# A change to a kernel

A Trainium2 kernel in raw Bass. Each change is traced through the code before it is run; then its result is given, and at the end why.

## The inputs

From the reference program:

~~~python
D_MODEL = 1024
BATCH = 1
SEQ = 1024
DEPTH = 1
DEC_BATCH = 8
DEC_SEQ = 1
PAST_LEN = 8192
PAGE_SIZE = 128
MIX_W = D_MODEL // 2
CHUNK = 128
A_GROUPS = 4
CONV_B = 3
POOL_WINDOWS = (2, 4, 8, 16)
POOL_CTX = 15
CONV_D = 31
N_BRANCH = 4
N_GROUPS_MOE = 4
EXPERTS_PER_GROUP = 8
N_EXPERTS = N_GROUPS_MOE * EXPERTS_PER_GROUP
TOP_K = 2
D_EXPERT = D_MODEL // 4
MOE_BLOCK = 128
EPS = 1e-6
D_IN = 2 * MIX_W + 3 * MIX_W + MIX_W + 2 * MIX_W + N_BRANCH * D_MODEL
SPLITS = (MIX_W, 2 * MIX_W, 3 * MIX_W, 4 * MIX_W, 5 * MIX_W, 6 * MIX_W, 7 * MIX_W, 8 * MIX_W)
kernel_name = 'hybrid_gmlp_conv_pool_conformer_hmoe_step'
~~~

The reference program's inputs, by name, type and shape:

~~~text
x_prompt: float32 [1, 1024, 1024]
x_sample: float32 [8, 1, 1024]
state_conv_b: float32 [1, 8, 2, 512]
state_pool: float32 [1, 8, 15, 512]
state_conv_d: float32 [1, 8, 30, 512]
c_prompt: float32 [1, 1024]
c_sample: float32 [8, 1024]
w_mod: float32 [1, 1024, 6144]
b_mod: float32 [1, 6144]
norm1_g: float32 [1, 1024]
norm2_g: float32 [1, 1024]
w_in: float32 [1, 1024, 8192]
a_ln_g: float32 [1, 512]
a_ln_b: float32 [1, 512]
a_ws: float32 [1, 4, 128, 128]
a_bs: float32 [1, 4, 128]
conv_b_w: float32 [1, 3, 512]
pool_w: float32 [1, 4, 128, 128]
pool_scale: float32 [1, 512]
conv_d_w: float32 [1, 31, 512]
conv_d_b: float32 [1, 512]
d_ln_g: float32 [1, 512]
d_ln_b: float32 [1, 512]
w_branch: float32 [1, 4, 512, 1024]
w_out: float32 [1, 1024, 1024]
w_rg: float32 [1, 1024, 4]
b_rg: float32 [1, 4]
w_re: float32 [1, 1024, 32]
b_re: float32 [1, 32]
w_eg: float32 [1, 32, 1024, 256]
w_eu: float32 [1, 32, 1024, 256]
w_ed: float32 [1, 32, 256, 1024]
final_g: float32 [1024]
~~~

## The kernel

This version passes the check below. Parts that the changes do not touch are left out, as marked.

~~~python
from contextlib import ExitStack
import numpy as np
import concourse.bass as bass
from concourse import mybir
F32 = mybir.dt.float32
F32R = mybir.dt.float32r
I32 = mybir.dt.int32
U32 = mybir.dt.uint32
ALU = mybir.AluOpType
ACT = mybir.ActivationFunctionType
AXX = mybir.AxisListType.X
P = 128
# ... lines 13 to 26 left out
TILES = LP // P + 1
NE = 32
NG = 4
FE = 256
BLOCKS = 50
MIN_BLOCKS = 18
NPAIR = 24
GUW = KD * 2 * FE
WB = 4
# ... lines 36 to 39 left out
MIX_PAIRS = {"D": 4, "A": 2, "B": 6, "C": 2}
# ... lines 41 to 45 left out
def columns():
    at, where = 0, {}
    for name, n in (("ident", P), ("ones", P), ("cT", KD * 32),
                    ("cbw", 3 * KW), ("cdw", KW * CD), ("cdb", KW), ("dlg", KW), ("dlb", KW), ("pscale", KW),
                    ("ws00", KW), ("bs00", KW), ("st_b", KW * NS * 2), ("poolw", KW * P), ("inv", KW * PC),
                    ("modT", 16 * NV), ("psums", KW * NS), ("dsums", KW * NS), ("stats", 16),
                    ("tail_b", KW * 10), ("tail_p", KW * 23), ("smp", 2 * NS)):
        where[name] = (at, at + n)
        at += n
    return where, at
COLS, SMALL = columns()
LOADED = COLS["modT"][0]
def early_columns():
    at, where = 0, {}
    for name, n in (("wv", KD * W), ("st_d", KW * NS * (CD - 1)), ("st_p", KW * NS * PC), ("alg", W),
                    ("alb", W), ("aws", KW * P), ("abs", KW * P), ("vs", W)):
        where[name] = (at, at + n)
        at += n
    return where, at
ECOLS, EARLY = early_columns()
# ... lines 66 to 72 stand in the diff
    return where, at
R3, R3W = routing_columns()
BE = 150
class Steps:
    def __init__(self, eng, sem):
        self.eng, self.sem, self.n = eng, sem, 0
    def link(self, ins):
        ins.then_inc(self.sem, 1)
        self.n = self.n + 1
        self.eng.wait_ge(self.sem, self.n)
    def loop(self, i, first, per):
        self.base, self.first, self.per = self.n, first, per
        self.n = (i - first) * per + self.base
    def done(self, turns):
        self.n = self.base + turns * self.per
def evacuated(q):
    n = (6 if q % 2 == 0 else 4) + q // 2
    if q >= Q0["C"]:
        n += min(2, (q - Q0["C"]) // 2)
# ... lines 92 to 94 left out
def build(nc, A, O):
    ctx = ExitStack()
    with ctx:
        def sem(name):
            return ctx.enter_context(nc.semaphore(name))
        def tensor(name, shape, dtype=F32, where=ctx):
            return where.enter_context(nc.sbuf_tensor(name, shape, dtype))
        sm = tensor("sm", [P, SMALL])
        wts = tensor("wts", [P, 2, TILES])
        slots = tensor("slots", [P, 2 * TILES], I32)
        block_e = tensor("block_e", [P, BLOCKS + 2], I32)
        table = tensor("table", [P, BLOCKS], I32)
        with ExitStack() as c3:
            we = tensor("we", [P, WB, EW], F32, c3)
# ... lines 109 to 130 left out
        y_hi, y_lo, xt, h2, turn, MK, rt, ri, r3 = area(
            "area_y", 2 * KW * T, [("y_hi", [P, KW * T], F32R), ("y_lo", [P, KW * T], F32R)],
            [("xt", [P, 2, D], F32), ("h2", [P, 2, D], F32), ("turn", [P, 2 * D], F32),
             ("MK", [P, 3, TILES * NE], F32), ("rt", [P, 160], F32), ("ri", [P, 16], U32), ("r3", [P, R3W], F32)])
# ... lines 135 to 138 left out
        G, m_hi, in_place, in_block = area(
            "area_G", KW * GLW + KW * T, [("G", [P, KW * GLW + KW * T], F32)], [("m_hi", [P, KD, T], F32R)],
            [("in_place", [P, 2 * TILES, P], F32R), ("in_block", [P, 2 * TILES, BLOCKS], F32R)])
        S = tensor("S", [P, 3 * SW])
        zeros = tensor("zeros", [P, 512])
        m, m_lo = area("area_m", KD * T, [("m", [P, KD * T], F32)], [("m_lo", [P, KD, T], F32R)])
        ps = ctx.enter_context(nc.psum_tensor("ps", [P, 8, 512], F32))
# ... lines 146 to 153 left out
        cmp_ = turn[:, 0:BLOCKS * NE]
# ... lines 155 to 157 left out
        ident, ones = c("ident"), c("ones")
        cT = c("cT").rearrange("p (k v) -> p k v", k=KD)
        modT = c("modT").rearrange("p (n v) -> p n v", n=16)
        mod_rows = [S[:, at:at + 512] for at in (SW, SW + 512, 2 * SW + 512)]
# ... lines 162 to 174 left out
        slab = [mem[:, at:at + SLAB] for mem, at in [(h_area[:, j // 4, :], j % 4 * SLAB) for j in range(8)]
# ... lines 176 to 245 left out
        dve_step = sem("dve_step")
# ... lines 247 to 254 left out
        rows_s_in = sem("rows_s_in")
        r3_in = sem("r3_in")
        rows_in = sem("rows_in")
        xt_in = [sem("xt_in0"), sem("xt_in1")]
        o_prod = sem("o_prod")
        o_read = sem("o_read")
        x1_done = sem("x1_done")
        x1_out = [sem("x1_out0"), sem("x1_out1")]
        x1_sq = sem("x1_sq")
        x1_var = sem("x1_var")
        x1_rstd = sem("x1_rstd")
        h2_done = sem("h2_done")
        h2_out = [sem("h2_out0"), sem("h2_out1")]
        h2_turned = sem("h2_turned")
        h2T_done = sem("h2T_done")
        logit_prod = sem("logit_prod")
        logit_read = sem("logit_read")
        gexp_in, gexp_done = sem("gexp_in"), sem("gexp_done")
# ... lines 273 to 279 stand in the diff
        table_done = sem("table_done")
        idx_done = sem("idx_done")
        xg_in = [sem("xg_in0"), sem("xg_in1")]
        we_in = [sem("we_in%d" % j) for j in range(WB)]
        wd_in = [sem("wd_in%d" % j) for j in range(WB)]
        turned, xgT_done, gu_prod, silu_done, hm_done = (sem(n) for n in ("turned", "xgT_done", "gu_prod", "silu_done", "hm_done"))
        hm_turned, hmT_done, y_prod, y_copied = (sem(n) for n in ("hm_turned", "hmT_done", "y_prod", "y_copied"))
        y_out = [sem("y_out0"), sem("y_out1")]
        gathers = sem("gathers")
        fg_in = sem("fg_in")
        g2_in = sem("g2_in")
        y12_in = [sem("y12_in%d" % j) for j in range(TILES)]
        x1_in = [sem("x1_in%d" % j) for j in range(YB)]
        y1_scaled = sem("y1_scaled")
        c_sq_in, c_sq = sem("c_sq_in"), sem("c_sq")
        c_var, c_rstd = sem("c_var"), sem("c_rstd")
        c_normed, c_done = sem("c_normed"), sem("c_done")
        out_st = [sem("out_st%d" % j) for j in range(YB)]
# ... lines 298 to 301 left out
        yd = nc.dram_tensor("y_scratch", (BLOCKS * P, D), F32).ap()
        def tile_rows(t):
            return (t * P, P) if t < TILES - 1 else (LP, NS)
        def r(name):
            a, b = R3[name]
            return r3[:, a:b]
        def send(sp, t):
            at, n = tile_rows(t)
            sp.wait_ge(c_done, t + 1)
            sp.dma_start(O["y"][at:at + n, :], x1[0:n, t % YB, :]).then_inc(out_st[t % YB], 16)
        def load_x1(sp, t):
            at, n = tile_rows(t)
            sp.dma_start(x1[0:n, t % YB, :], x1d[at:at + n, :]).then_inc(x1_in[t % YB], 16)
        def load_rows(sp, dst, dst_s, vec, done):
            by_vector = modd.rearrange("s (j v) n -> s v j n", v=32)
            halves = slice(2 * (vec % 2), 2 * (vec % 2) + 2)
# ... lines 318 to 324 left out
        block = ctx.enter_context(nc.Block())
        @block.sync
        def _(sp):
# ... lines 328 to 356 left out
            pair, gpair = 0, 0
            for name in ("D", "A", "gA", "B", "gB", "C", "gC", "gD"):
                n = MIX_PAIRS.get(name, KD)
                src, at = (A["w_mix"], pair) if name in MIX_PAIRS else (A["w_gate"], gpair)
                q0 = Q0[name]
                width = src.shape[2]
                with sp.Fori(1 if name == "D" else 0, n) as i:
                    sp.wait_ge(hi_done, q0 + 2 * i)
                    sp.wait_ge(lo_done, q0 + 2 * i)
                    sp.dma_start(rawf[:, 0:width], src[bass.ds(at + i, 1)].rearrange("o p n -> (o p) n")
# ... lines 367 to 371 left out
                if name in MIX_PAIRS:
                    pair += n
# ... lines 374 to 390 left out
            def load_x(t):
                at, n = tile_rows(t)
                sp.dma_start(xt[0:n, t % 2, :], A["x_tok"][at:at + n, :]).then_inc(xt_in[t % 2], 16)
# ... lines 394 to 406 left out
            sp.dma_start(r3[:, :], A["routing"]).then_inc(r3_in, 16)
            sp.wait_ge(wo_lo_done[0], KD // 2)
            sp.wait_ge(wo_lo_done[1], KD // 2)
            sp.wait_ge(m_lo_done, KD)
            for j, vec in enumerate(vectors):
                load_rows(sp, None, rows_s[0:NS, j, :], vec, rows_s_in)
            for t in range(TILES):
                at, n = tile_rows(t)
                sp.wait_ge(x1_done, t + 1)
                sp.dma_start(x1d[at:at + n, :], xt[0:n, t % 2, :]).then_inc(x1_out[t % 2], 16)
                sp.wait_ge(h2_done, t + 1)
                sp.dma_start(h2d[at:at + n, :], h2[0:n, t % 2, :]).then_inc(h2_out[t % 2], 16)
                if t + 2 < TILES:
                    sp.wait_ge(x1_out[t % 2], 16 * (t // 2 + 1))
                    n2 = tile_rows(t + 2)[1]
                    sp.dma_start(xt[0:n2, t % 2, :], A["x_tok"][(t + 2) * P:(t + 2) * P + n2, :]
                                 ).then_inc(xt_in[t % 2], 16)
            sp.wait_ge(blocks_done, 1)
            sp.wait_ge(rank_prod, 1)
            sp.wait_ge(x1_out[0], 16 * 5)
# ... lines 427 to 433 stand in the diff
                    sp.wait_ge(gu_prod, b - 3)
                sp.dma_start(we[:, place, 0:GUW], A["w_exp"][bass.ds(ex, 1), :, 0:GUW].rearrange("o p n -> (o p) n")
                             ).then_inc(we_in[place], 16)
                if wait:
                    sp.wait_ge(y_prod, b - 3)
                sp.dma_start(we[:, place, GUW:], A["w_exp"][bass.ds(ex, 1), :, GUW:].rearrange("o p n -> (o p) n")
                             ).then_inc(wd_in[place], 16)
            for b in range(WB):
                if b == 2:
# ... lines 443 to 448 stand in the diff
                        for s in range(2):
                            load_experts(4 * j + 4 + 2 * pair + s, 2 * pair + s, True)
            sp.wait_ge(y_zero, 16 * 2 * (BLOCKS - MIN_BLOCKS))
            load_rows(sp, g2r[:, 0, :], g2r[0:NS, 1, :], 3, g2_in)
            sp.dma_start(fg[:, :], A["final_g"]).then_inc(fg_in, 16)
            for t in range(YB):
                load_x1(sp, t)
            for t in range(TILES):
                send(sp, t)
                if t >= 1 and t + YB - 1 < TILES:
                    sp.wait_ge(out_st[t - 1], 16)
                    load_x1(sp, t + YB - 1)
            for j in range(YB):
                sp.wait_ge(out_st[j], 16 * (2 if j + YB < TILES else 1))
            sp.wait_ge(stored, 16 * 7)
        @block.tensor
        def _(pe):
            pe.wait_ge(small_in, 16)
# ... lines 467 to 473 left out
            for j in range(8):
                mod_slab(j)
                if j == 2:
                    pe.wait_ge(sq_added, KD - 1)
                    for t in range(TILES):
                        at, n = tile_rows(t)
                        mmi = pe.matmul(ps[0:n, 0, t:t + 1], sbf(2, at, n), ones[:, 0:1], start=True, stop=True)
                    mmi.then_inc(sq_prod, 1)
                if j == 3:
                    pe.wait_ge(rstd_ready, 1)
                    for t in range(TILES):
                        at, n = tile_rows(t)
                        mmi = pe.matmul(ps[:, 3 + t // 4, (t % 4) * P:(t % 4) * P + n], st[0:n, t:t + 1].to_broadcast([n, P]),
                                        ident[0:n, 0:n], start=True, stop=True)
                    mmi.then_inc(rstd_row, 1)
            pe.wait_ge(mod_ready, 1)
            for n in range(4):
                mmi = pe.transpose(ps[:, 7, n * P:(n + 1) * P], mod_rows[0][:, n * P:(n + 1) * P], ident)
            mmi.then_inc(mod_turned, 1)
            for t in range(TILES):
                at, n = tile_rows(t)
# ... lines 495 to 498 left out
                for k in range(KD):
# ... lines 500 to 502 left out
                    for x, (l, w) in enumerate(((h_hi, wvh), (h_hi, wvl), (h_lo, wvh))):
                        mmi = pe.matmul(ps[0:n, 3 * (t % 2), :], l[:, k, at:at + n], w[:, k, :],
# ... lines 505 to 533 left out
            for g in range(KW):
# ... lines 535 to 541 left out
                pe.matmul(ps[:, 3 * s, 400:400 + NS], e("vs")[0:NS, g * P:(g + 1) * P], ident[0:NS, 0:NS],
# ... lines 543 to 582 left out
            def project(t):
                at, n = tile_rows(t)
# ... lines 585 to 589 left out
                for k in range(KD):
# ... lines 591 to 593 left out
                    for x, (l, w) in enumerate(((m_hi, wo_hi), (m_hi, wo_lo), (m_lo, wo_hi))):
                        for a in range(2):
                            mmi = pe.matmul(ps[0:n, b + a, :], l[:, k, at:at + n], w[:, k, a * 512:(a + 1) * 512],
                                            start=(k == 0 and x == 0), stop=(k == KD - 1 and x == 2))
                mmi.then_inc(o_prod, 1)
            def turn_h2(t):
                at, n = tile_rows(t)
# ... lines 601 to 603 left out
                for k in range(KD):
                    mmi = pe.transpose(ps[:, 4 + k // 4, (k % 4) * P:(k % 4) * P + n],
                                       h2[0:n, t % 2, k * P:(k + 1) * P], ident[0:n, 0:n])
                mmi.then_inc(h2_turned, 1)
            def logits(t):
                at, n = tile_rows(t)
# ... lines 610 to 614 left out
                for k in range(KD):
                    mmi = pe.matmul(ps[0:n, 6, 0:36], h2T[:, k, 0:n], r("wr").rearrange("p (k n) -> p k n", k=KD)[:, k, :],
                                    start=(k == 0), stop=(k == KD - 1))
                mmi.then_inc(logit_prod, 1)
            MS = MK[:, 2, :].rearrange("p (t e) -> p t e", t=TILES)
            def ranks(t):
                pe.wait_ge(mask_done, min(t + 1, TILES))
                for u in range(min(t + 1, TILES)):
                    mmi = pe.matmul(ps[:, 7, t * NE:(t + 1) * NE], r("tri") if u == t else ones, MS[:, u, :],
                                    start=(u == 0), stop=(u == min(t, TILES - 1)))
                return mmi
            for t in range(TILES + 2):
                if t < TILES:
                    project(t)
                if t > 1:
                    logits(t - 2)
                if 0 < t <= TILES:
                    turn_h2(t - 1)
                if t > 2:
# ... lines 634 to 649 stand in the diff
                b = 2 * i + s
                pe.wait_ge(xg_in[s], 16 * (i + 1))
                if not first:
                    pe.wait_ge(xgT_done, b)
                for k in range(KD):
                    mmi = pe.transpose(ps[:, k // 4, (k % 4) * P:(k % 4 + 1) * P], xg[:, s, k * P:(k + 1) * P], ident)
                mmi.then_inc(turned, 1)
            def turn_hidden(b):
                pe.wait_ge(hm_done, b + 1)
                for f in range(2):
                    mmi = pe.transpose(ps[:, 4, f * P:(f + 1) * P], hm[:, f * P:(f + 1) * P], ident)
                mmi.then_inc(hm_turned, 1)
            def gate_up(b, s, place, loads):
                pe.wait_ge(we_in[place], 16 * loads)
                pe.wait_ge(xgT_done, b + 1)
                wv = we[:, place, 0:KD * 2 * FE].rearrange("p (k n) -> p k n", k=KD)
                for k in range(KD):
                    mmi = pe.matmul(ps[:, 2 + s, :], xgT[:, s, k, :], wv[:, k, :], start=(k == 0), stop=(k == KD - 1))
                mmi.then_inc(gu_prod, 1)
            def down(b, place, loaded, first=False):
                pe.wait_ge(wd_in[place], loaded)
# ... lines 671 to 673 left out
                wv = we[:, place, KD * 2 * FE:].rearrange("p (f n) -> p f n", f=2)
# ... lines 675 to 686 left out
            with pe.Fori(0, NPAIR // 2) as j:
                for p in range(2):
                    i = 2 * j + 1 + p
                    with pe.If(i < rest + 1):
                        for s in range(2):
                            b, place = 4 * j + 2 + 2 * p + s, (2 + 2 * p + s) % WB
                            turn(i + s, 1 - s)
                            turn_hidden(b - 1)
                            gate_up(b, s, place, j + 1 + p)
                            down(b - 1, (place - 1) % WB, 16 * j + 16 + 16 * (p if s else 0))
            turn_hidden(2 * rest + 1)
            with pe.If(odd > 0):
                down(2 * rest + 1, 1, 8 * rest + 16)
            with pe.If(odd < 1):
                down(2 * rest + 1, 3, 8 * rest + 8)
        @block.scalar
        def _(act):
# ... lines 704 to 712 left out
            for a in range(2):
                half = slice(a * KD * W // 2, (a + 1) * KD * W // 2)
# ... lines 715 to 764 left out
            def gates(name):
                q0 = Q0[name]
                def pair(i, more=True):
# ... lines 768 to 775 left out
                if name != "gD":
                    with act.Fori(0, KD) as i:
                        pair(i)
                    return
                pair(0)
                with act.Fori(1, KD - 1) as i:
                    pair(i)
                    merged_hi(i - 1)
                pair(KD - 1, False)
# ... lines 785 to 825 left out
            def normalise(t):
                n, s = tile_rows(t)[1], t % 2
                act.wait_ge(x1_done, t + 1)
                act.activation(sq[0:n, :], xt[0:n, s, :], ACT.Square, accum_out=rt[0:n, 140:141]).then_inc(x1_sq, 1)
                act.wait_ge(x1_var, t + 1)
                act.activation(rt[0:n, 141:142], rt[0:n, 141:142], ACT.Sqrt).then_inc(x1_rstd, 1)
            def h2_columns(t):
                n = tile_rows(t)[1]
                act.wait_ge(h2_turned, t + 1)
                if t:
                    act.wait_ge(logit_prod, t)
                act.activation(h2T[:, :, 0:n].rearrange("p (a k) n -> p a k n", a=2),
                               ps[:, 4:6, :].rearrange("p a (k n) -> p a k n", k=4)[:, :, :, 0:n], ACT.Copy
                               ).then_inc(h2T_done, 1)
            def exponentials(t):
                n = tile_rows(t)[1]
                act.wait_ge(gexp_in, t + 1)
                act.activation(rt[0:n, 60:64], rt[0:n, 0:4], ACT.Exp, bias=rt[0:n, 142:143],
                               accum_out=rt[0:n, 143:144]).then_inc(gexp_done, 1)
                act.wait_ge(eexp_in, t + 1)
                act.activation(rt[0:n, 145:146], rt[0:n, 144:145], ACT.Exp).then_inc(eexp_done, 1)
            for t in range(TILES + 2):
                if t < TILES:
                    normalise(t)
                if 0 < t <= TILES:
                    h2_columns(t - 1)
# ... lines 852 to 858 stand in the diff
                act.wait_ge(turned, b + 1)
                if used:
                    act.wait_ge(gu_prod, b - 1)
                act.activation(xgT[:, s, :, :].rearrange("p (a k) n -> p a (k n)", a=2), ps[:, 0:2, :], ACT.Copy
                               ).then_inc(xgT_done, 1)
            def silu(b, s, used=True):
                act.wait_ge(gu_prod, b + 1)
                if used:
                    act.wait_ge(hm_done, b)
                act.activation(sg[:, :], ps[:, 2 + s, 0:FE], ACT.Silu).then_inc(silu_done, 1)
            def store(b, s):
                act.wait_ge(y_copied, b + 1)
                act.dma_start(yd[bass.ds(b * P, P), :], yb[:, s, :]).then_inc(y_out[s], 16)
            columns_out(0, 0, False)
            columns_out(1, 1, False)
            silu(0, 0, False)
            columns_out(2, 0)
            silu(1, 1)
            store(0, 0)
            with act.Fori(1, NPAIR) as i:
                with act.If(i < rest + 1):
# ... lines 880 to 883 left out
            store(2 * rest + 1, 1)
            act.wait_ge(y_out[0], 16 * rest + 16)
            act.wait_ge(y_out[1], 16 * rest + 16)
# ... lines 887 to 907 left out
        @block.gpsimd
        def _(pool):
            pool.memset(zeros[:, :], 0.0).then_inc(zeros_ready, 1)
            for a in range(2):
                half = slice(a * KD * W // 2, (a + 1) * KD * W // 2)
# ... lines 913 to 921 left out
            pool.affine_select(out=aws, in_=aws, compare_op=ALU.is_ge, fill=0.0, base=0,
                               pattern=[[0, KW], [1, P]], channel_multiplier=-1).then_inc(masked, 1)
            def split_lo(pr, s, wait=True):
                pool.wait_ge(raw_in, 16 * (pr + 1))
                pool.wait_ge(hi_done, 2 * pr + s + 1)
                if wait:
                    pool.wait_ge(grp, 2 * pr + s - 1)
                pool.tensor_tensor(w_lo[:, s, :, :].rearrange("p k n -> p (k n)"), raw[:, s, :],
                                   w_hi[:, s, :, :].rearrange("p k n -> p (k n)").bitcast(F32), ALU.subtract
                                   ).then_inc(lo_done, 1)
            pool.wait_ge(mod_ready, 3)
            split_lo(0, 0, False)
            split_lo(0, 1, False)
            with pool.Fori(1, N_GROUPS // 2) as i:
                for s in range(2):
                    split_lo(i, s)
            for k in range(0, KD, 2):
                pool.wait_ge(wo_hi_done, k + 1)
# ... lines 940 to 949 stand in the diff
                    pool.wait_ge(turned, b - 1)
                pool.tensor_copy(idx[:, s:s + 1], table[:, bass.ds(b, 1)]).then_inc(idx_done, 1)
                pool.wait_ge(idx_done, b + 1)
                pool.sem_inc(gathers, 1)
                pool.indirect_dma_start(
                    xg[:, s, :], None, h2d, bass.IndirectOffsetOnAxis(ap=idx[:, s:s + 1].bitcast(U32), axis=0)
                ).then_inc(xg_in[s], 16)
# ... lines 957 to 962 stand in the diff
                    gather(i + 1, 0)
            pool.wait_ge(y_out[0], 16 * rest + 16)
            pool.wait_ge(y_out[1], 16 * rest + 16)
            pool.sem_inc(gathers, 1)
            for t in range(TILES):
                n = tile_rows(t)[1]
                for ch in range(2):
                    j = ch * TILES + t
                    pool.indirect_dma_start(
                        y12[0:n, t, ch, :], None, yd,
                        bass.IndirectOffsetOnAxis(ap=slots[0:n, j:j + 1].bitcast(U32), axis=0)
                    ).then_inc(y12_in[t], 16)
            pool.wait_ge(fg_in, 16)
            for t in range(TILES):
                n, x = tile_rows(t)[1], x1[0:tile_rows(t)[1], t % YB, :]
                pool.wait_ge(c_normed, t + 1)
                pool.tensor_tensor(x, x, fg[0:n, :], ALU.mult).then_inc(c_done, 1)
        @block.vector
        def _(dve):
            steps = Steps(dve, dve_step)
            link = steps.link
            SUB, ADD, MUL = ALU.subtract, ALU.add, ALU.mult
            tt, ts, stt, cp = dve.tensor_tensor, dve.tensor_scalar, dve.scalar_tensor_tensor, dve.tensor_copy
# ... lines 986 to 992 left out
            link(ts(st[:, 0:TILES - 1], ps[:, 0, 0:TILES - 1], 1.0 / D, EPS, MUL, ADD))
            ts(st[0:NS, TILES - 1:TILES], ps[0:NS, 0, TILES - 1:TILES], 1.0 / D, EPS, MUL, ADD).then_inc(evac[0], 1)
# ... lines 995 to 997 left out
            tt(xT[:, :, LP:T], xT[:, :, LP:T], ps[:, 5, 0:NS].unsqueeze(1).to_broadcast([P, KD, NS]), MUL).then_inc(scaled, 1)
# ... lines 999 to 1001 left out
            def modulation(s, scale):
                R, at = mod_rows[s], slice(scale, scale + 64)
                link(tt(R, ps[:, 7 if s == 2 else 6, :], mod_const[:, s, :], ADD))
                if scale >= 0:
                    link(stt(R[at], R[at], 1.0, mod_const[at, 3, :], ADD, MUL))
# ... lines 1007 to 1012 left out
            link(cp(modT.rearrange("p (j n) v -> p n j v", j=4),
# ... lines 1014 to 1018 left out
            for k in range(KD):
                hk = h_f[:, k, :]
                ts(hk[:, 0:LP], xT[:, k, 0:LP], modT[:, 8 + k, 0:1], modT[:, k, 0:1], MUL, ADD).then_inc(h_f32, 1)
                if k % 2:
                    dve.wait_ge(h_f32, k + 1)
                    dve.wait_ge(h_hi_done, k + 1)
                    tt(h_lo[:, k - 1, :], h_f[:, k - 1, :], h_hi[:, k - 1, :].bitcast(F32), SUB
                       ).then_inc(h_lo_done[0], 1)
            dve.wait_ge(early_in, 16)
            for t in range(TILES):
# ... lines 1029 to 1031 left out
                link(ts(w[:, 3:4], w[:, 0:1], -1.0 / W, None, MUL))
                ts(v, v, w[:, 3:4], None, ADD).then_inc(v_dve, 1)
                dve.wait_ge(v_act, 2 * t + 1)
                link(ts(w[:, 2:3], w[:, 1:2], 1.0 / W, EPS, MUL, ADD))
                dve.reciprocal(w[:, 2:3], w[:, 2:3]).then_inc(v_dve, 1)
                dve.wait_ge(v_act, 2 * t + 2)
                link(stt(v, v, w[:, 2:3], e("alg")[0:n], MUL, MUL))
# ... lines 1039 to 1045 left out
            for ch in range(KW):
                scr = sbf(2, 0, NS * (CD - 1)).rearrange("p (b l) -> p b l", b=NS)
                link(tt(scr, st_d[:, ch], cdw[:, ch, 0:CD - 1].unsqueeze(1).to_broadcast([P, NS, CD - 1]), MUL))
                link(dve.tensor_reduce(dsums[:, ch, :], scr, AXX, ADD))
                link(dve.tensor_reduce(psums[:, ch, :], st_p[:, ch, :, PC + 1 - 2 ** (ch + 1):PC], AXX, ADD))
# ... lines 1051 to 1057 left out
            def split_y(ch, src):
                link(cp(yh[:, ch, :], src))
                tt(yl[:, ch, :], src, yh[:, ch, :].bitcast(F32), SUB).then_inc(y_done, 1)
            for g in range(KW):
# ... lines 1062 to 1067 left out
                tt(sbf(2, 0, LP).rearrange("p (a n t) -> p a n t", a=2, n=4), ps[:, 6:8, :].rearrange("p a (n t) -> p a n t", n=4),
                   abs_[:, g, :].unsqueeze(1).unsqueeze(1).to_broadcast([P, 2, 4, P]), ADD).then_inc(gate_read, 1)
# ... lines 1070 to 1075 left out
            def tap(ch, l):
                x = gl[:, ch, :]
                link(stt(dc[:, ch, 0:LP], gl[:, ch, bass.ds(l, LP)], cdw[:, ch, bass.ds(l, 1)], dc[:, ch, 0:LP],
                         MUL, ADD))
            def first_tap(ch):
                link(ts(dc[:, ch, 0:LP], gl[:, ch, 0:LP], cdw[:, ch, 0:1], c("cdb")[:, ch:ch + 1], MUL, ADD))
                link(stt(dc[:, ch, LP:T], gl[:, ch, GLW - NS:GLW], cdw[:, ch, CD - 1:CD], dsums[:, ch, :], MUL, ADD))
                link(ts(dc[:, ch, LP:T], dc[:, ch, LP:T], c("cdb")[:, ch:ch + 1], None, ADD))
# ... lines 1084 to 1098 left out
            def merged_lo(j):
                dve.wait_ge(m_hi_done, j + 1)
                one = lambda ap: ap[:, bass.ds(j, 1), :].rearrange("p o t -> p (o t)")
                tt(one(m_lo), one(mm), one(m_hi).bitcast(F32), SUB).then_inc(m_lo_done, 1)
# ... lines 1103 to 1126 left out
            for ch in range(KW):
# ... lines 1128 to 1136 left out
                link(ts(o[:, 0:LP], cx[:, 0:LP], cbw[:, 0, ch:ch + 1], None, MUL))
                link(ts(o[:, LP:T], st_b[:, ch, :, 0], cbw[:, 0, ch:ch + 1], None, MUL))
                link(stt(o[:, 0:LP], cx[:, 1:LP + 1], cbw[:, 1, ch:ch + 1], o[:, 0:LP], MUL, ADD))
                link(stt(o[:, LP:T], st_b[:, ch, :, 1], cbw[:, 1, ch:ch + 1], o[:, LP:T], MUL, ADD))
                link(stt(o, cx[:, 2:], cbw[:, 2, ch:ch + 1], o, MUL, ADD))
                link(cp(tail_b[:, ch, :], cx[:, LP:LP + 10]))
# ... lines 1143 to 1154 left out
            ts(three(ln_row(0)), pset(1), 1.0 / W, None, MUL).then_inc(evac[1], 1)
            X = PC + LP
            for ch in range(KW):
# ... lines 1158 to 1169 left out
                link(stt(p[:, PC:X], src[:, PC:X], 1.0 / width, x0[:, PC:X], MUL, SUB))
                link(tt(p[:, PC:2 * PC], src[:, PC:2 * PC], inv[:, ch, :], MUL))
                link(tt(p[:, PC:2 * PC], p[:, PC:2 * PC], x0[:, PC:2 * PC], SUB))
                link(tt(p[:, X:X + NS], psums[:, ch, :], x0[:, X:X + NS], ADD))
                link(cp(tail_p[:, ch, :], x0[:, LP:LP + PC + NS]))
                stt(p[:, X:X + NS], p[:, X:X + NS], 1.0 / width, x0[:, X:X + NS], MUL, SUB).then_inc(pooled, 1)
                if ch == 0:
                    dve.wait_ge(evac[1], evacuated(Q0["C"] + 1))
                    for j in range(KW):
                        tt(dc[:, j, :], dc[:, j, :], ln_row(0), SUB).then_inc(ln_mean, 1)
                dve.wait_ge(pool_prod, ch + 1)
                o = sbf(3 - pooled_in(ch))
                ts(three(o), pset(s), c("pscale")[:, ch:ch + 1], None, MUL).then_inc(evac[s], 1)
                dve.wait_ge(evac[s], evacuated(q + 2) - (1 if ch == 1 else 0))
                split_y(ch, o)
                if ch == 1:
                    dve.wait_ge(ln_prod, 2 * KW)
                    ts(three(ln_row(1)), pset(1), 1.0 / W, EPS, MUL, ADD).then_inc(evac[1], 1)
# ... lines 1188 to 1196 left out
            for ch in range(KW):
                dve.wait_ge(ln_y, KW + ch + 1)
                tt(yl[:, ch, :], dc[:, ch, :], yh[:, ch, :].bitcast(F32), SUB).then_inc(y_done, 1)
            gates("gD")
            for k in range(1, KD, 2):
                dve.wait_ge(wo_hi_done, k + 1)
                tt(wo_lo[:, k, :], wo_raw[k % 3], wo_hi[:, k, :].bitcast(F32), SUB).then_inc(wo_lo_done[1], 1)
            dve.wait_ge(rows_in, 16 * 3)
            dve.wait_ge(r3_in, 16)
            M1, M2, MS = (MK[:, j, :].rearrange("p (t e) -> p t e", t=TILES) for j in range(3))
            link(dve.memset(MK[:, :, (TILES - 1) * NE:], 0.0))
            link(dve.memset(slots[:, :], 0))
            link(dve.memset(rt[:, 40:48], -3.0e38))
            two = lambda ap: ap.rearrange("p (a n) -> p a n", a=2)
            def residual(t):
                n, s = tile_rows(t)[1], t % 2
                R = rows if t < TILES - 1 else rows_s
                if t == TILES - 1:
                    dve.wait_ge(rows_s_in, 16 * 3)
                z = rt[0:n, :]
# ... lines 1217 to 1226 left out
                link(ts(z[:, 141:142], z[:, 140:141], 1.0 / D, EPS, MUL, ADD))
                dve.reciprocal(z[:, 141:142], z[:, 141:142]).then_inc(x1_var, 1)
                dve.wait_ge(x1_rstd, t + 1)
                link(stt(h2[0:n, s, :], xt[0:n, s, :], z[:, 141:142], R[0:n, 1, :], MUL, MUL))
                tt(h2[0:n, s, :], h2[0:n, s, :], R[0:n, 2, :], ADD).then_inc(h2_done, 1)
            def route(t):
                n = tile_rows(t)[1]
                z = rt[0:n, :]
# ... lines 1235 to 1238 left out
                link(cp(z[:, 40:44], z[:, 0:4]))
                link(dve.max(z[:, 48:56], z[:, 40:48]))
                link(dve.max_index(zi[:, 0:8], z[:, 48:56], z[:, 40:48]))
                link(cp(z[:, 56:57], zi[:, 0:1]))
                ts(z[:, 142:143], z[:, 48:49], -1.0, None, MUL).then_inc(gexp_in, 1)
                link(ts(z[:, 116:120], r("iota")[0:n, 0:NG], z[:, 56:57], None, ALU.is_equal))
                link(tt(z[:, 64:96].rearrange("p (g e) -> p g e", g=NG), z[:, 4:36].rearrange("p (g e) -> p g e", g=NG),
                        z[:, 116:120].unsqueeze(2).to_broadcast([n, NG, 8]), MUL))
                link(dve.tensor_reduce(z[:, 96:104], z[:, 64:96].rearrange("p (g e) -> p e g", g=NG), AXX, ADD))
                link(dve.max(z[:, 104:112], z[:, 96:104]))
                link(dve.max_index(zi[:, 8:16], z[:, 104:112], z[:, 96:104]))
                tt(z[:, 144:145], z[:, 105:106], z[:, 104:105], SUB).then_inc(eexp_in, 1)
                link(cp(z[:, 112:114], zi[:, 8:10]))
                link(stt(z[:, 114:116], z[:, 56:57].to_broadcast([n, 2]), 8.0, z[:, 112:114], MUL, ADD))
                link(ts(M1[0:n, t, :], r("iota")[0:n], z[:, 114:115], None, ALU.is_equal))
                link(ts(M2[0:n, t, :], r("iota")[0:n], z[:, 115:116], None, ALU.is_equal))
                tt(MS[0:n, t, :], M1[0:n, t, :], M2[0:n, t, :], ADD).then_inc(mask_done, 1)
                dve.wait_ge(gexp_done, t + 1)
                dve.wait_ge(eexp_done, t + 1)
                link(ts(z[:, 146:147], z[:, 145:146], 1.0, z[:, 143:144], ADD, MUL))
                link(dve.reciprocal(wts[0:n, 0, t:t + 1], z[:, 146:147]))
                link(tt(wts[0:n, 1, t:t + 1], wts[0:n, 0, t:t + 1], z[:, 145:146], MUL))
            for t in range(TILES + 2):
                if t < TILES:
                    residual(t)
# ... lines 1264 to 1318 stand in the diff
                tt(hm[:, :], ps[:, 2 + s, FE:2 * FE], sg[:, :], MUL).then_inc(hm_done, 1)
            def hidden_columns(b):
                dve.wait_ge(hm_turned, b + 1)
                cp(hmT[:, :, :].rearrange("p f n -> p (f n)"), ps[:, 4, 0:2 * P]).then_inc(hmT_done, 1)
            def copy_y(b, i, s, used=True):
                dve.wait_ge(y_prod, b + 1)
                if used:
                    dve.wait_ge(y_out[s], 16 * i)
                cp(two(yb[:, s, :]), ps[:, 5:7, :]).then_inc(y_copied, 1)
            hidden(0, 0)
            hidden_columns(0)
            hidden(1, 1)
            copy_y(0, 0, 0, False)
            hidden_columns(1)
            hidden(2, 0)
            copy_y(1, 0, 1, False)
            hidden_columns(2)
            hidden(3, 1)
            copy_y(2, 1, 0)
            with dve.Fori(2, NPAIR) as i:
                with dve.If(i < rest + 1):
# ... lines 1340 to 1345 left out
            hidden_columns(2 * rest + 1)
            copy_y(2 * rest + 1, rest, 1)
            dve.wait_ge(g2_in, 32)
            def combine(t):
# ... lines 1350 to 1353 left out
                link(stt(b_, b_, wts[0:n, 1, t:t + 1], a, MUL, ADD))
# ... lines 1355 to 1357 left out
            def last_norm(t):
# ... lines 1359 to 1362 left out
                link(ts(rstd, total, 1.0 / D, EPS, MUL, ADD))
# ... lines 1364 to 1369 left out
def kernel(**inputs):
    import concourse.bacc as bacc
    from concourse.bass_utils import run_bass_kernel_spmd
    a = {k: np.asarray(v) for k, v in inputs.items()}
    f = np.float32
    def chan(x, n):
        x = np.moveaxis(x, -1, 0)
        return np.moveaxis(x.reshape((n, P) + x.shape[1:]), 0, 1)
    def kmaj(w):
        return w.reshape(-1, P, w.shape[1]).transpose(1, 0, 2)
    def rep(x):
        return np.broadcast_to(x.reshape(1, -1), (P, x.size))
    def fill(where, width, parts):
        out = np.zeros((P, width), f)
        for name, x in parts.items():
            lo, hi = where[name]
            out[:, lo:hi] = np.asarray(x).reshape(P, hi - lo)
        return out
    x = np.concatenate([a["x_prompt"][0], a["x_sample"][:, 0]], axis=0)
    cc = np.concatenate([a["c_prompt"], a["c_sample"]], axis=0)
    eye = np.eye(P, dtype=f)
    inv = np.stack([1.0 / np.minimum(np.arange(PC) + 1, 2 ** (g + 1)) for g in range(KW)]).astype(f)
    ws = a["a_ws"][0]
    cT = np.zeros((P, KD, 32), f)
    cT[:, :, 0:NV] = chan(cc, KD)
    mod_const = np.zeros((4, 32, 4, 512), f)
    for s in range(3):
        mod_const[:, 0:NV, s] = a["b_mod"][0].reshape(3, 4, 1, 512)[s]
    mod_const[:, 0:NV, 3] = np.concatenate([a["norm2_g"][0], a["norm1_g"][0]]).reshape(4, 1, 512)
    small = fill(COLS, LOADED, dict(
        ident=eye, ones=np.ones((P, P), f), cT=cT, cbw=np.moveaxis(chan(a["conv_b_w"][0], KW), 2, 1), cdw=chan(a["conv_d_w"][0], KW),
# ... lines 1401 to 1407 left out
    def cols(first, n=P):
        return w_in[:, :, first:first + n].reshape(P, -1)
    u, gb, gc, xin, pin, ga, gg = (x_ * W for x_ in (0, 2, 3, 4, 5, 6, 7))
    order = []
    for ch in range(KW):
        order += [gg + ch * P, ga + ch * P]
    order += [u + ch * P for ch in range(KW)]
    for ch in range(KW):
        order += [gc + ch * P, xin + ch * P, gb + ch * P]
    order += [pin + ch * P for ch in range(KW)]
    w_mix = np.stack([cols(o) for o in order]).reshape(-1, 2, P, KD * P).transpose(0, 2, 1, 3).reshape(-1, P, 2 * KD * P)
    w_gate = np.stack([np.concatenate([cols(8 * W + br * D + j * P), kmaj(a["w_branch"][0, br][:, j * P:(j + 1) * P]
                                                                     ).reshape(P, -1)], axis=1)
                       for br in range(4) for j in range(KD)])
    gu = np.concatenate([a["w_eg"][0], a["w_eu"][0]], axis=2).reshape(NE, KD, P, 2 * FE).transpose(0, 2, 1, 3)
    dn = a["w_ed"][0].reshape(NE, 2, P, D).transpose(0, 2, 1, 3)
    routing = np.zeros((P, R3W), f)
    routing[:, slice(*R3["tri"])] = np.triu(np.ones((P, P), f), 1)
# ... lines 1426 to 1432 stand in the diff
    routing[:, slice(*R3["sign"])] = (-1.0) ** np.arange(NPAIR)
    routing[:, slice(*R3["br"])] = np.concatenate([a["b_rg"][0], a["b_re"][0]])
    routing[:, slice(*R3["wr"])] = kmaj(np.concatenate([a["w_rg"][0], a["w_re"][0]], axis=1)).reshape(P, -1)
    arrays = dict(
        small=small, xT=chan(x, KD), early=early,
        w_mod=kmaj(a["w_mod"][0]).reshape(P, KD, 3, SLAB).transpose(2, 1, 0, 3).reshape(24, P, SLAB),
        mod_const=mod_const.reshape(P, -1), w_mix=w_mix, w_gate=w_gate,
        w_out=kmaj(a["w_out"][0]), x_tok=x, routing=routing,
        w_exp=np.concatenate([gu.reshape(NE, P, -1), dn.reshape(NE, P, -1)], axis=2), final_g=rep(a["final_g"]),
        state_b=a["state_conv_b"][0], state_p=a["state_pool"][0], state_d=a["state_conv_d"][0])
    arrays = {k: np.ascontiguousarray(v) for k, v in arrays.items()}
    shapes = dict(y=(T, D), v_s=(NS, W), keep_b=(NS, 1, W), keep_p=(NS, PC - 1, W), keep_d=(NS, CD - 2, W),
                  tail_b=(P, KW, 10), tail_p=(P, KW, 23), tail_d=(P, KW, 38))
    nc = bacc.Bacc("TRN2", target_bir_lowering=False, num_devices=1)
    A = {k: nc.dram_tensor(k, v.shape, mybir.dt.from_np(v.dtype), kind="ExternalInput").ap() for k, v in arrays.items()}
    O = {k: nc.dram_tensor("out_" + k, v, F32, kind="ExternalOutput").ap() for k, v in shapes.items()}
    build(nc, A, O)
    r = run_bass_kernel_spmd(nc, [arrays], core_ids=[0]).results[0]
    o = {k: np.asarray(r["out_" + k]) for k in shapes}
# ... lines 1452 to 1454 left out
    def state(keep, tail):
        return np.concatenate([keep, tail[-NS:, None, :]], axis=1)[None]
    return (o["y"][None, :LP], o["y"][LP:, None], tb[None, None, :2], tp[None, None, :PC], td[None, None, :CD - 1],
            state(o["keep_b"], tb), state(o["keep_p"], tp), state(o["keep_d"], td), o["v_s"][None, :, None])
~~~

## The check

Each version is built for the chip and then run in the instruction-level simulator with its race detector on. The run must end, and the outputs must be finite and agree with the reference within bounds. A version can fail by a data race, a semaphore race, a deadlock, NaN or inf, wrong values, a read of memory that it has not written, or a refusal by the build. The simulator fills memory that was never written with NaN and refuses most reads of bytes that still belong to an earlier tile. The race detector takes semaphore waits and drains, with what follows from them, as order. Queue order serves between TensorE's matmuls and transposes, except in the row-tile case below; on another engine it does not order a compute instruction's write after an earlier compute instruction's read, whatever the distance. It also counts as data races, when nothing orders them, two engines on one PSUM bank and 32-partition quadrant, reads included; two matmuls from different row tiles of one tiling mode into one bank and quadrant; and two Pool instructions in which different Q7 cores both read or both write the same 16 partitions, the cores being counted from each operand's start partition. A wait on an engine's compute instruction covers its earlier compute instructions. Most reads of SBUF or PSUM bytes last written under another tensor's name are refused, padding included.

## Change 1, to the kernel above

~~~diff
--- before.py
+++ after.py
@@ -66,7 +66,8 @@
 EARLY_LOADED = ECOLS["vs"][0]
 def routing_columns():
     at, where = 0, {}
-    for name, n in (("tri", P), ("iota", NE), ("thr", TILES), ("blocks", BLOCKS), ("places", P), ("pair", NPAIR), ("sign", NPAIR),
+    for name, n in (("tri", P), ("iota", NE), ("thr", TILES), ("blocks", BLOCKS), ("after", BLOCKS), ("places", P),
+                    ("pair", NPAIR), ("sign", NPAIR),
                     ("tokens", TILES), ("br", NG + NE), ("wr", KD * (NG + NE))):
         where[name] = (at, at + n)
         at += n
@@ -273,7 +274,6 @@
         eexp_in, eexp_done = sem("eexp_in"), sem("eexp_done")
         mask_done = sem("mask_done")
         rank_prod = sem("rank_prod")
-        slots_done = sem("slots_done")
         expert_in, expert_prod = sem("expert_in"), sem("expert_prod")
         blocks_done = sem("blocks_done")
         hot_done, table_prod = sem("hot_done"), sem("table_prod")
@@ -427,7 +427,6 @@
             sp.wait_ge(x1_out[1], 16 * 4)
             sp.wait_ge(h2_out[0], 16 * 5)
             sp.wait_ge(h2_out[1], 16 * 4)
-            rest = sp.value_load(block_e[0:1, BLOCKS:BLOCKS + 1], min_val=0, max_val=NPAIR - 1)
             def load_experts(b, place, wait):
                 ex = sp.value_load(block_e[0:1, bass.ds(b, 1)], min_val=0, max_val=NE - 1)
                 if wait:
@@ -443,6 +442,8 @@
                     sp.wait_ge(gathers, 2)
                     sp.wait_ge(table_done, 1)
                 load_experts(b, b, False)
+            sp.wait_ge(blocks_done, 2)
+            rest = sp.value_load(block_e[0:1, BLOCKS:BLOCKS + 1], min_val=0, max_val=NPAIR - 1)
             with sp.Fori(0, NPAIR // 2 - 1) as j:
                 for pair in range(2):
                     with sp.If(2 * j + pair + 2 < rest + 1):
@@ -634,16 +635,16 @@
                     ranks(t - 3)
             ranks(TILES - 1)
             ranks(TILES).then_inc(rank_prod, 1)
-            pe.wait_ge(expert_in, 1)
-            pe.matmul(ps[:, 5, 0:BLOCKS], rt[:, BE:BE + 1].to_broadcast([P, P]), ident[:, 0:BLOCKS], start=True, stop=True
-                      ).then_inc(expert_prod, 1)
             pe.wait_ge(hot_done, 1)
             for j in range(2 * TILES):
                 mmi = pe.matmul(ps[:, 6, 0:BLOCKS], in_place[:, j, :], in_block[:, j, :],
                                 start=(j == 0), stop=(j == 2 * TILES - 1))
             mmi.then_inc(table_prod, 1)
+            pe.wait_ge(expert_in, 1)
+            pe.matmul(ps[:, 5, 0:BLOCKS], rt[:, BE:BE + 1].to_broadcast([P, P]), ident[:, 0:BLOCKS], start=True, stop=True
+                      ).then_inc(expert_prod, 1)
             pe.wait_ge(table_done, 1)
-            pe.wait_ge(blocks_done, 1)
+            pe.wait_ge(blocks_done, 2)
             rest = pe.value_load(block_e[0:1, BLOCKS:BLOCKS + 1], min_val=0, max_val=NPAIR - 1)
             odd = pe.value_load(block_e[0:1, BLOCKS + 1:BLOCKS + 2], min_val=0, max_val=1)
             def turn(i, s, first=False):
@@ -852,7 +853,7 @@
                 if t > 1:
                     exponentials(t - 2)
             act.wait_ge(table_done, 1)
-            act.wait_ge(blocks_done, 1)
+            act.wait_ge(blocks_done, 2)
             act.wait_ge(y_zero, 16 * 2 * (BLOCKS - MIN_BLOCKS))
             rest = act.value_load(block_e[0:1, BLOCKS:BLOCKS + 1], min_val=0, max_val=NPAIR - 1)
             def columns_out(b, s, used=True):
@@ -940,10 +941,8 @@
                 pool.tensor_tensor(wo_lo[:, k, :], wo_raw[k % 3], wo_hi[:, k, :].bitcast(F32), ALU.subtract
                                    ).then_inc(wo_lo_done[0], 1)
             pool.wait_ge(table_done, 1)
-            pool.wait_ge(blocks_done, 1)
             pool.wait_ge(h2_out[0], 16 * 5)
             pool.wait_ge(h2_out[1], 16 * 4)
-            rest = pool.value_load(block_e[0:1, BLOCKS:BLOCKS + 1], min_val=0, max_val=NPAIR - 1)
             def gather(i, s, used=True):
                 b = 2 * i + s
                 if used:
@@ -957,6 +956,8 @@
             gather(0, 0, False)
             gather(0, 1, False)
             gather(1, 0)
+            pool.wait_ge(blocks_done, 2)
+            rest = pool.value_load(block_e[0:1, BLOCKS:BLOCKS + 1], min_val=0, max_val=NPAIR - 1)
             with pool.Fori(1, NPAIR) as i:
                 with pool.If(i < rest + 1):
                     gather(i, 1)
@@ -1264,55 +1265,48 @@
                 if t > 1:
                     route(t - 2)
             dve.wait_ge(rank_prod, 1)
-            cnt = rt[:, 0:NE]
-            div, mod = rt[:, 0:2 * TILES], rt[:, 32:32 + 2 * TILES]
-            block_odd = rt[:, BE + 2:BE + 3]
-            slot_f = rt[:, 128:128 + 2 * TILES]
-            nb, end, base = rt[:, 32:64], rt[:, 64:96], rt[:, 96:128]
-            big = cmp_[:, 0:NE * 9].rearrange("p (e j) -> p e j", e=NE)
-            link(cp(cnt, ps[:, 7, TILES * NE:(TILES + 1) * NE]))
-            link(tt(big, cnt.unsqueeze(2).to_broadcast([P, NE, 9]), r("thr").unsqueeze(1).to_broadcast([P, NE, 9]),
-                    ALU.is_gt))
+            nb, end, base, expert = rt[:, 32:64], rt[:, 64:96], rt[:, 96:128], rt[:, BE:BE + 1]
+            big = cmp_[:, 0:NE * TILES].rearrange("p (e j) -> p e j", e=NE)
+            link(tt(big, ps[:, 7, TILES * NE:(TILES + 1) * NE].unsqueeze(2).to_broadcast([P, NE, TILES]),
+                    r("thr").unsqueeze(1).to_broadcast([P, NE, TILES]), ALU.is_gt))
             link(dve.tensor_reduce(nb, big, AXX, ADD))
             link(dve.tensor_tensor_scan(end, ones[:, 0:NE], nb, 0.0, MUL, ADD))
+            link(tt(base, end, nb, SUB))
+            rank = cmp_[:, 0:TILES * NE].rearrange("p (t e) -> p t e", t=TILES)
+            link(stt(rank, ps[:, 7, 0:TILES * NE].rearrange("p (t e) -> p t e", t=TILES), 1.0 / P,
+                     base.unsqueeze(1).to_broadcast([P, TILES, NE]), MUL, ADD))
+            M12 = MK[:, 0:2, :].rearrange("p c (t e) -> p c t e", t=TILES)
+            link(tt(M12, M12, rank.unsqueeze(1).to_broadcast([P, 2, TILES, NE]), MUL))
+            slot, place, block = (rt[:, at:at + 2 * TILES] for at in (128, 0, 32))
+            link(dve.tensor_reduce(slot, MK[:, 0:2, :].rearrange("p c (t e) -> p (c t) e", t=TILES), AXX, ADD))
+            hot = [P, 2 * TILES, BLOCKS]
+            link(tt(in_block[:, :, :], slot.unsqueeze(2).to_broadcast(hot), r("blocks").unsqueeze(1).to_broadcast(hot),
+                    ALU.is_ge))
+            link(dve.tensor_reduce(block, in_block[:, :, :].bitcast(F32), AXX, ADD))
+            link(tt(place, slot, block, SUB))
+            link(tt(in_block[:, :, :], block.unsqueeze(2).to_broadcast(hot), r("after").unsqueeze(1).to_broadcast(hot),
+                    ALU.is_equal))
+            tok = r("tokens").unsqueeze(1).unsqueeze(3).to_broadcast([P, 2, TILES, BLOCKS])
+            by_choice = in_block[:, :, :].rearrange("p (c t) b -> p c t b", c=2)
+            link(tt(by_choice, by_choice.bitcast(F32), tok, MUL))
+            tt(in_place[:, :, :], place.unsqueeze(2).to_broadcast([P, 2 * TILES, P]),
+               r("places").unsqueeze(1).to_broadcast([P, 2 * TILES, P]), ALU.is_equal).then_inc(hot_done, 1)
             link(ts(cmp_[:, 0:NE], end, r("tokens")[:, 0:1], None, ALU.is_le))
-            link(dve.tensor_reduce(rt[:, BE:BE + 1], cmp_[:, 0:NE], AXX, ADD))
-            ts(rt[:, BE:BE + 1], rt[:, BE:BE + 1], float(NE - 1), None, ALU.min).then_inc(expert_in, 1)
+            link(dve.tensor_reduce(expert, cmp_[:, 0:NE], AXX, ADD))
+            ts(expert, expert, float(NE - 1), None, ALU.min).then_inc(expert_in, 1)
+            dve.wait_ge(table_prod, 1)
+            cp(table[:, :], ps[:, 6, 0:BLOCKS]).then_inc(table_done, 1)
+            dve.wait_ge(expert_prod, 1)
+            cp(block_e[:, 0:BLOCKS], ps[:, 5, 0:BLOCKS]).then_inc(blocks_done, 1)
             link(ts(cmp_[:, 0:NPAIR], r("pair"), end[:, NE - 1:NE], None, ALU.is_lt))
             link(dve.tensor_reduce(rt[:, BE + 1:BE + 2], cmp_[:, 0:NPAIR], AXX, ADD))
             link(ts(block_e[:, BLOCKS:BLOCKS + 1], rt[:, BE + 1:BE + 2], -1.0, None, ADD))
             link(tt(cmp_[:, 0:NPAIR], cmp_[:, 0:NPAIR], r("sign"), MUL))
-            link(dve.tensor_reduce(block_odd, cmp_[:, 0:NPAIR], AXX, ADD))
-            link(cp(block_e[:, BLOCKS + 1:BLOCKS + 2], block_odd))
-            dve.wait_ge(expert_prod, 1)
-            cp(block_e[:, 0:BLOCKS], ps[:, 5, 0:BLOCKS]).then_inc(blocks_done, 1)
-            link(tt(base, end, nb, SUB))
-            link(ts(base, base, float(P), None, MUL))
-            rank = cmp_[:, 0:TILES * NE].rearrange("p (t e) -> p t e", t=TILES)
-            link(tt(rank, ps[:, 7, 0:TILES * NE].rearrange("p (t e) -> p t e", t=TILES),
-                    base.unsqueeze(1).to_broadcast([P, TILES, NE]), ADD))
-            M12 = MK[:, 0:2, :].rearrange("p c (t e) -> p c t e", t=TILES)
-            link(tt(M12, M12, rank.unsqueeze(1).to_broadcast([P, 2, TILES, NE]), MUL))
-            link(dve.tensor_reduce(slot_f, MK[:, 0:2, :].rearrange("p c (t e) -> p (c t) e", t=TILES), AXX, ADD))
-            cp(slots[:, :], slot_f).then_inc(slots_done, 1)
-            hot = [P, 2 * TILES, BLOCKS]
-            link(ts(mod, slot_f, 1.0 / P, None, MUL))
-            link(tt(in_block[:, :, :], mod.unsqueeze(2).to_broadcast(hot), r("blocks").unsqueeze(1).to_broadcast(hot),
-                    ALU.is_ge))
-            link(dve.tensor_reduce(div, in_block[:, :, :].bitcast(F32), AXX, ADD))
-            link(ts(div, div, -1.0, None, ADD))
-            link(stt(mod, div, -float(P), slot_f, MUL, ADD))
-            link(tt(in_block[:, :, :], div.unsqueeze(2).to_broadcast(hot), r("blocks").unsqueeze(1).to_broadcast(hot),
-                    ALU.is_equal))
-            tok = r("tokens").unsqueeze(1).unsqueeze(3).to_broadcast([P, 2, TILES, BLOCKS])
-            by_choice = in_block[:, :, :].rearrange("p (c t) b -> p c t b", c=2)
-            link(tt(by_choice, by_choice.bitcast(F32), tok, MUL))
-            tt(in_place[:, :, :], mod.unsqueeze(2).to_broadcast([P, 2 * TILES, P]),
-               r("places").unsqueeze(1).to_broadcast([P, 2 * TILES, P]), ALU.is_equal).then_inc(hot_done, 1)
-            dve.wait_ge(table_prod, 1)
-            cp(table[:, :], ps[:, 6, 0:BLOCKS]).then_inc(table_done, 1)
+            link(dve.tensor_reduce(rt[:, BE + 2:BE + 3], cmp_[:, 0:NPAIR], AXX, ADD))
+            link(cp(block_e[:, BLOCKS + 1:BLOCKS + 2], rt[:, BE + 2:BE + 3]))
+            ts(slots[:, :], slot, float(P), None, MUL).then_inc(blocks_done, 1)
             dve.wait_ge(table_done, 1)
-            dve.wait_ge(blocks_done, 1)
+            dve.wait_ge(blocks_done, 2)
             rest = dve.value_load(block_e[0:1, BLOCKS:BLOCKS + 1], min_val=0, max_val=NPAIR - 1)
             def hidden(b, s):
                 dve.wait_ge(silu_done, b + 1)
@@ -1426,7 +1420,8 @@
     routing[:, slice(*R3["iota"])] = np.arange(NE)
     routing[:, slice(*R3["thr"])] = P * np.arange(9)
     routing[:, slice(*R3["blocks"])] = np.arange(BLOCKS)
-    routing[:, slice(*R3["places"])] = np.arange(P)
+    routing[:, slice(*R3["after"])] = np.arange(BLOCKS) + 1
+    routing[:, slice(*R3["places"])] = np.arange(P) / P - 1
     tokens = np.arange(P)[:, None] + P * np.arange(TILES)[None, :]
     routing[:, slice(*R3["tokens"])] = np.where(tokens < T, tokens, 0)
     routing[:, slice(*R3["pair"])] = 2 * np.arange(NPAIR)
~~~

### Trace

1. Hunks in order.
 - `routing_columns` gains `("after", BLOCKS)`, so `r3` is 50 columns wider.
 - `slots_done` is removed.
 - SP's `rest` load moves behind the first four expert loads, under `blocks_done` >= 2.
 - PE: the expert matmul (bank 5) moves after the table matmul (bank 6), and the wait becomes `blocks_done` 2.
 - ACT: the wait becomes 2.
 - Pool: the `blocks_done` wait and `rest` load move after three gathers.
 - DVE: the routing arithmetic is rewritten in block units. `table_done` now comes before `blocks_done` 1, then the pair and odd counts follow, then `slots` with `blocks_done` 2.
 - Host: `after` and `places` get new values.

2. Space for `r3`. The old width is 128+32+9+50+128+24+24+9+36+288 = 728, the new one 778. With TILES = 9, NS = 8 and T = 1032, `area_y` holds 2*4*1032 = 8256 words. The second set takes 2048+2048+2048+864+160+16+778 = 7962. It fits. The load `r3[:, :]` brings in every new column.

3. Is the arithmetic still right? `thr` is 128*j, so `nb` is ceil(count/128); `end` is its prefix sum and `base` is in blocks. `rank` = count/128 + base, a multiple of 1/128 below 50, exact in fp32. Take base 3, rank 5: slot = 3.0390625, and `is_ge` against 0..49 counts 4, so block = 4, which `after` matches at column 3. place = -0.9609375 = 5/128 - 1, which is `places[5]` exactly. For rank 127, place is -1/128, the last entry. Padded rows of tile 8 have zero masks, so slot 0, block 1, place -1, and their token is 0, which adds nothing. `slots` = slot*128 = 389 as an integer. The values agree.

4. Do the `rt` ranges collide? `place` is 0:18, `block` 32:50, `end` 64:96, `base` 96:128, `slot` 128:146, expert 150. `block` overwrites `nb` only after the linked `base`. `end` and `slot` survive to their late uses. The ACT columns 60:64 and 140:146 were finished under `gexp_done` and `eexp_done`. No collision here.

5. Operands and hazards in DVE's own chain. The new `tt(big, ...)` and `stt(rank, ...)` each take one PSUM tensor (bank 7, columns up to 320) and one SBUF tensor, which is legal: the Trainium skill's PSUM page allows VectorE one PSUM tensor input. `big` and `rank` share `cmp_[:, 0:288]`, but `link` waits after the reduce. Later `cmp_[:, 0:NE]` follows the linked M12 multiply. DVE's reads of banks 6 and 5 each wait for `table_prod` and `expert_prod`; while bank 6 is read PE writes only bank 5. PE enters the expert loop, which rewrites banks 0 to 6, only after `blocks_done` 2. These accesses are ordered.

6. Deadlock? DVE gives `hot_done`, then `expert_in`, then waits `table_prod`. PE waits in the order `hot_done`, `expert_in`, `table_done`, `blocks_done` 2. Pool needs only `table_done` for gathers 0 and 1, and `turned` 1 for gather 2, which PE supplies after `blocks_done` 2 once xg lands. SP's `gathers` 2 is met by gathers 0 and 1. There is no cycle. Both `blocks_done` increments come from DVE, with linked steps between, so waits at 1 and 2 are unambiguous.

7. Who consumes `slots`? Pool's combine gathers follow `blocks_done` 2, whose increment is on the `slots` write itself. That closes the removed `slots_done`.

8. Now the moved lifetime. The lines after `table_done` on DVE still write `cmp_[:, 0:NPAIR]` (that is `turn`), read `r("pair")`, `r("sign")`, `end` and `slot`, and write `rt` 151 and 152. In the old order, nothing in `area_y` was touched by DVE's routing code after `table_done`. What may be overwritten from then on?

9. SP's loads: `load_experts(b, b, False)` for b = 0..3. Places 0 and 1 go after `blocks_done` 1; from b = 2 the extra gate is `gathers` 2 and `table_done` 1. None of these waits covers the pair count, the odd count or the slots write. `sp.wait_ge(blocks_done, 2)` stands after all four loads.

10. Does `we` share bytes with `area_y`? `we = tensor("we", [P, WB, EW], F32, c3)` is opened inside `with ExitStack() as c3`. The `area("area_y", ...)` call stands at the outer indentation, after that block has closed, so the later areas can reuse its addresses. `EW` is 8*512 + 2*1024 = 6144 words, so `we` is 24576 words: places 0 and 1 end at 12288, places 2 and 3 cover 12288 to 24576. The old kernel, after `blocks_done` 1, still used `turn`, `MK`, `rt` and `r3` while places 0 and 1 loaded, so those places lie clear of them.

11. The wait on `table_done` at b = 2 points to places 2 and 3 covering bytes used until then: the working tensors of `area_y`, or `in_place`/`in_block` in `area_G`. If stacking ascends, clearance in step 10 puts `turn` at 12288 or above when `area_y` is inside the region, and `area_G` is allocated later. If place 2 or 3 reaches `area_G`, then `turn` to `r3` lie below it and inside 12288 to 24576. One consistent layout: a 16512-word area first (two halves of KD*T) puts `area_y` at 16512, `turn` at 20608 and `rt` at 23520, all in place 3. The exact layout is in lines left out.

12. Middle trip under that layout: DVE's `table_done` fires; Pool issues gathers 0 and 1; DVE completes `blocks_done` 1; SP passes b = 2 and then starts `we[:, 3]`. DVE may still be at `cmp_[:, 0:NPAIR]`, `end` or the `slots` read. No semaphore orders that DMA after those accesses. The DMA page orders a transfer only through semaphores waited on before issue, so the accesses are concurrent for the detector, whatever the timing. Values could also be corrupted, but the race is reported first.

13. Weighing: arithmetic, PSUM, semaphores and space all hold. The forecast is a data race between SP's expert loads to places 2 and 3 and DVE's tail after `table_done`. It rests on the printed allocation scope and the b = 2 gate; the hidden address layout leaves some room for a pass.

Verdict before the run: it fails with a data race (chance of passing: 32 in 100).

### Result

The version failed with a data race.

~~~text
RaceCondition: Single-core race (core 0)
WRITE(we) without proper synchronization with prior op READ(turn) which is DVE instruction #700, but this WRITE is only synchronized with DVE instructions through #695. The current op is SDMA packets on HWDGE queue of SP (qSPDynamicHW) engines 0,1,2,3,4,5,6,7,8,9,10,11,12,13,14,15 (#196 on engine 0).
Prior Instruction I-6252 : DVE TensorReduce wait:S[dve_step]>=455 out=[dt.float32@rt_set+152:[[160, 128], [1, 1]]] in=[dt.float32@turn_set:[[2048, 128], [1, 24]]] op=AluOpType.add axis=AxisListType.X  update:S[dve_step]++1
Current Instruction I-485 :  SP DMACopy out=[dt.float32@we_set+18432:[[24576, 128], [1, 4096]], R64[SP_bcreg0_lo:SP_bcreg0_hi]] in=[dt.float32@w_exp_set:R[SP_tmp_483][[6144, 128], [1, 4096]], R64[SP_bcreg0_lo:SP_bcreg0_hi]] queue=qSPDynamicHW mode=Copy oob_is_err=True cce_op=AluOpType.bypass single_packet=False ant_dge_precooked=True  update:S[we_in3]+=16
~~~

## Trying a fix

Steps 9 to 12 found this fault. The write `we_set+18432`, width 4096, is place 3's gate-up load; DVE #700 is the linked reduce of `cmp_[:, 0:NPAIR]`, while SP's waits reach only #695. Places 2 and 3 need `blocks_done` 2 before issue.

~~~diff
--- before.py
+++ after.py
@@ -442,6 +442,6 @@
                     sp.wait_ge(gathers, 2)
                     sp.wait_ge(table_done, 1)
+                    sp.wait_ge(blocks_done, 2)
                 load_experts(b, b, False)
-            sp.wait_ge(blocks_done, 2)
             rest = sp.value_load(block_e[0:1, BLOCKS:BLOCKS + 1], min_val=0, max_val=NPAIR - 1)
             with sp.Fori(0, NPAIR // 2 - 1) as j:
~~~

The second `blocks_done` increment is on the `slots` write, DVE's last access to `area_y`, so the loads for places 2 and 3 follow the whole tail. DVE reaches it without needing those loads, so no cycle arises, and the later `rest` load stays covered. The remaining risk is that the early Pool gathers write `xg` over bytes of `area_y`, whose layout is left out; that seems unlikely. Chance of passing: 85 in 100.

The patched version passed the check.

The run confirms that the `blocks_done` 2 wait ahead of b = 2 closes the race, and that the early Pool gathers raise none; the patched version was not run on a chip. The patch cures the fault and gives up place 2's overlap with DVE's tail. "Places 2 and 3 need `blocks_done` 2" is shown for place 3 only: place 2's need rests on left-out lines. The kept `table_done` wait is now redundant.

## Why change 1 failed

The rule, from the stated check: a wait on an engine's compute instruction covers its earlier compute instructions, not its later ones. In the passing kernel the counts stood before the `block_e[:, 0:BLOCKS]` copy, and `table_done` came after DVE's other routing work, so SP's two waits covered everything. The DMA page puts any wait on the issuing sequencer, so on a chip the DMA could overwrite `turn` early and spoil the odd count (not run).

The trace in hindsight. Steps 8, 9 and 12 decided it. Step 6 is false in "Pool needs only `table_done` for gathers 0 and 1": Pool also waits for `h2_out[0]` at 80 and `h2_out[1]` at 64, which leaves the no-cycle finding intact. Step 11's addresses, such as `turn` at 20608, are a guess resting on left-out lines. Its "all in place 3" is also false in that layout: 16512 lies in place 2 (12288 to 18432), and of the three addresses that it names only those of `turn` and `rt` fall in place 3. The load spans 18432 to 22528 of `we`, which would hold 20608, but the message does not print that address. The failing run settles that `turn` overlaps place 3; it does not name `MK`, `r3` or the `slots` read, nor place 2. The patched version holds both places back, so its pass does not tell whether place 2 needed the wait.

To carry over. When instructions are moved behind a semaphore increment, check each wait on that semaphore that frees shared addresses: a write into reused memory, here a DMA, must be ordered after the last accesses to its old contents in the new order, reads and writes alike.
